# A change to a kernel

A Trainium2 kernel in Tile. Each change is traced through the code before it is run; then its result is given, and at the end why.

## The inputs

From the reference program:

~~~python
D_MODEL = 1024
BATCH = 1
SEQ = 512
DEPTH = 1
DEC_BATCH = 1
DEC_SEQ = 32
PAST_LEN = 256
CHUNK = 64
N_META = 16
D_FF = 2816
D_CONV = 1024
CONV_WIDTH = 3
N_HEADS = 16
QK_NOPE = 64
QK_ROPE = 32
QK_DIM = QK_NOPE + QK_ROPE
V_HEAD = 64
Q_LORA = 384
KV_LORA = 128
ROPE_THETA = 10000.0
RMS_EPS = 1e-6
Q_BLOCK = 128
NEG_INF = -1e30
COL_SIZES = (D_CONV, D_CONV, D_CONV, Q_LORA, KV_LORA, QK_ROPE, D_MODEL, D_MODEL)
D_IN_ALL = sum(COL_SIZES)
kernel_name = "hybrid_shortconv_mla_macaron_stream_step"
_drawn_inputs = setup_inputs
def setup_inputs(seed: int = 0) -> dict:
    key = jax.random.key(seed)
    ks = jax.random.split(key, 32)
    f32 = jnp.float32
    def nrm(k, shape, scale):
        return jax.random.normal(k, shape, f32) * scale
    def gain(k, dim):
        return 1.0 + 0.02 * jax.random.normal(k, (DEPTH, dim), f32)
    return {
        "x_prompt": nrm(ks[0], (BATCH, SEQ, D_MODEL), 1.0),
        "x_sample": nrm(ks[1], (DEC_BATCH, DEC_SEQ, D_MODEL), 1.0),
        "cache_conv": nrm(ks[2], (DEPTH, DEC_BATCH, CONV_WIDTH - 1, D_CONV), 1.0),
        "cache_kv_latent": nrm(ks[3], (DEPTH, DEC_BATCH, PAST_LEN, KV_LORA), 1.0),
        "cache_k_rope": nrm(ks[4], (DEPTH, DEC_BATCH, PAST_LEN, QK_ROPE), 1.0),
        "meta_tokens": nrm(ks[5], (N_META, D_MODEL), 1.0),
        "ffn1_norm": gain(ks[6], D_MODEL),
        "ffn1_w_gate": nrm(ks[7], (DEPTH, D_MODEL, D_FF), D_MODEL ** -0.5),
        "ffn1_w_up": nrm(ks[8], (DEPTH, D_MODEL, D_FF), D_MODEL ** -0.5),
        "ffn1_w_down": nrm(ks[9], (DEPTH, D_FF, D_MODEL), D_FF ** -0.5),
        "mix_norm": gain(ks[10], D_MODEL),
        "w_in_all": nrm(ks[11], (DEPTH, D_MODEL, D_IN_ALL), D_MODEL ** -0.5),
        "conv_w": nrm(ks[12], (DEPTH, CONV_WIDTH, D_CONV), CONV_WIDTH ** -0.5),
        "w_conv_out": nrm(ks[13], (DEPTH, D_CONV, D_MODEL), D_CONV ** -0.5),
        "q_a_norm": gain(ks[14], Q_LORA),
        "w_uq": nrm(ks[15], (DEPTH, Q_LORA, N_HEADS * QK_DIM), Q_LORA ** -0.5),
        "kv_a_norm": gain(ks[16], KV_LORA),
        "w_ukv": nrm(ks[17], (DEPTH, KV_LORA, N_HEADS * (QK_NOPE + V_HEAD)), KV_LORA ** -0.5),
        "q_norm": gain(ks[18], QK_DIM),
        "k_norm": gain(ks[19], QK_DIM),
        "w_mla_out": nrm(ks[20], (DEPTH, N_HEADS * V_HEAD, D_MODEL), (N_HEADS * V_HEAD) ** -0.5),
        "w_out_all": nrm(ks[21], (DEPTH, D_MODEL, D_MODEL), D_MODEL ** -0.5),
        "ffn2_norm": gain(ks[22], D_MODEL),
        "ffn2_w_gate": nrm(ks[23], (DEPTH, D_MODEL, D_FF), D_MODEL ** -0.5),
        "ffn2_w_up": nrm(ks[24], (DEPTH, D_MODEL, D_FF), D_MODEL ** -0.5),
        "ffn2_w_down": nrm(ks[25], (DEPTH, D_FF, D_MODEL), D_FF ** -0.5),
    }
def setup_inputs(seed=0):
    import zlib
    import numpy as np
    out = dict(_drawn_inputs(seed))
    spreads = {}
    factors = {'ffn1_norm': 4.803,
     'q_a_norm': 8.0,
     'kv_a_norm': 2.746,
     'q_norm': 8.0,
     'k_norm': 8.0,
     'ffn2_norm': 7.95,
     'cache_conv': 3.876}
    for name, (base, spread) in spreads.items():
        noise = np.random.default_rng([zlib.crc32(name.encode()), seed]).standard_normal(out[name].shape)
        drawn = base * np.exp(spread * noise) if base else spread * noise
        out[name] = __import__('jax').numpy.asarray(drawn.astype(out[name].dtype))
    for name, factor in factors.items():
        out[name] = (out[name] * factor).astype(out[name].dtype)
    return out
~~~

## The kernel

This version passes the check below.

~~~python
from contextlib import ExitStack
import numpy as np
import concourse.bacc as bacc
import concourse.bass as bass
import concourse.tile as tile
from concourse import mybir
from concourse._compat import with_exitstack
from concourse.bass_utils import run_bass_kernel_spmd
from concourse.masks import make_identity
F32 = mybir.dt.float32
F32R = mybir.dt.float32r
I32 = mybir.dt.int32
AF = mybir.ActivationFunctionType
ALU = mybir.AluOpType
AX = mybir.AxisListType
PSUM = bass.MemoryType.PSUM
DRAM = bass.MemoryType.DRAM
P = 128
D = 1024
KD = D // P
META, SAMP, SEQ, PAST = 16, 32, 512, 256
MS = META + SAMP
T = MS + SEQ
L = SAMP + SEQ
FF = 2816
NF = FF // P
HEADS, NOPE, ROPE, QK, VD = 16, 64, 32, 96, 64
HALF = ROPE // 2
QLORA, KVL = 384, 128
KQ = QLORA // P
EPS = 1e-6
CHUNK = 64
NQ = SEQ // P
G = 4
NG = HEADS // G
OB, OC, OV = 0, D, 2 * D
OQ = 3 * D
OKV = OQ + QLORA
OGC = OKV + KVL + ROPE
OGM = OGC + D
KEYS = PAST + SAMP + META + SEQ
KP = PAST + SAMP
QP = 96
QW = QP + SAMP + SEQ
NEG = -1e30
WMAX = 1152
@with_exitstack
def encoder_step(ctx: ExitStack, tc: tile.TileContext, i, o, dbg=None):
    nc = tc.nc
    V, S, PE, GP = nc.vector, nc.scalar, nc.tensor, nc.gpsimd
    def dma(out, in_):
        return nc.sync.dma_start(out, in_)
    def f(ap):
        return ap.bitcast(F32)
    gp = ctx.enter_context(tc.tile_pool(name="glob", bufs=1))
    wp = ctx.enter_context(tc.tile_pool(name="wts", bufs=3))
    dp = ctx.enter_context(tc.tile_pool(name="spill", bufs=1, space=DRAM))
    ident = gp.tile([P, P], F32, tag="ident", name="ident")
    make_identity(nc, ident)
    ones = gp.tile([P, 1], F32, tag="ones", name="ones")
    GP.memset(ones, 1.0)
    cT = gp.tile([P, 72], F32, tag="cT", name="cT")
    gkv = gp.tile([P, KVL], F32, tag="gkv", name="gkv")
    cs = gp.tile([P, 5, 2, HALF], F32, tag="cs", name="cs")
    xh = gp.tile([P, KD, T], F32R, tag="xh", name="xh")
    xl = gp.tile([P, KD, T], F32R, tag="xl", name="xl")
    r1 = gp.tile([P, 5], F32, tag="r1", name="r1")
    r2 = gp.tile([P, 5], F32, tag="r2", name="r2")
    r3 = gp.tile([P, 5], F32, tag="r3", name="r3")
    gqk = gp.tile([P, 2], F32, tag="gqk", name="gqk")
    y_dram = dp.tile([KD, P, T], F32, tag="y_dram", name="y_dram")
    cy_dram = dp.tile([KD, P, L], F32, tag="cy_dram", name="cy_dram")
    at_dram = dp.tile([KD, P, L], F32, tag="at_dram", name="at_dram")
    G1, GM, G2, GQA, CW, CC = 0, 8, 16, 24, 27, 51
    def split(hi, lo, src):
        S.copy(hi, src)
        V.tensor_sub(lo, src, f(hi))
    def wblock(srcs):
        raw = wp.tile([P, WMAX], F32, tag="wr", name="wr")
        hi = wp.tile([P, WMAX], F32R, tag="wh", name="wh")
        lo = wp.tile([P, WMAX], F32R, tag="wl", name="wl")
        pos = 0
        views = []
        for src in srcs:
            k, c = src.shape[0] // P, src.shape[1]
            dma(
                raw[:, pos : pos + k * c].rearrange("p (k c) -> p k c", c=c),
                src.rearrange("(k p) c -> p k c", p=P),
            )
            views.append(
                tuple(
                    t[:, pos : pos + k * c].rearrange("p (k c) -> p k c", c=c)
                    for t in (hi, lo)
                )
            )
            pos += k * c
        split(hi[:, :pos], lo[:, :pos], raw[:, :pos])
        return views
    def mm3(out, a, b, start, stop):
        PE.matmul(out, a[0], b[0], start=start, stop=False)
        PE.matmul(out, a[0], b[1], start=False, stop=False)
        PE.matmul(out, a[1], b[0], start=False, stop=stop)
    def rsqrt(pool, out, v, n, tag):
        sh = list(v.shape)
        a = pool.tile(sh, F32, tag=tag + "a", name=tag + "a")
        b = pool.tile(sh, F32, tag=tag + "b", name=tag + "b")
        V.tensor_scalar(
            out.bitcast(I32), v.bitcast(I32), -0.5, 1597463007.0, op0=ALU.mult, op1=ALU.add
        )
        for _ in range(3):
            V.tensor_mul(a, out, out)
            V.scalar_tensor_tensor(b, a, -0.5, v, op0=ALU.mult, op1=ALU.mult)
            V.scalar_tensor_tensor(out, b, 1.5, out, op0=ALU.add, op1=ALU.mult)
    def spread(psum, rstd, R, n_ms, meta_first):
        for t in range(5):
            ps = psum.tile([P, 512], F32, tag="acc", name="spread")
            n = P if t < 4 else n_ms
            PE.matmul(
                ps[:, :n],
                rstd[:n, t : t + 1].to_broadcast([n, P]),
                ident[:n, :n],
                start=True,
                stop=True,
            )
            if t < 4:
                V.tensor_copy(R[:, MS + t * P : MS + (t + 1) * P], ps[:, :P])
            elif meta_first:
                V.tensor_copy(R[:, :MS], ps[:, :MS])
            else:
                V.tensor_copy(R[:, META:MS], ps[:, :SAMP])
                if n_ms > SAMP:
                    V.tensor_copy(R[:, :META], ps[:, SAMP:MS])
    def halves(ap, lo=0):
        n = (T - lo) // 2
        return ap[:, lo:].rearrange("p (h n) -> p h n", n=n)
    def ffn(pool, psum, wg, wu, wd, lo, y, R, chunks, done):
        n = (T - lo) // 2
        Rv = halves(R, lo)
        cols = [slice(lo + j * n, lo + (j + 1) * n) for j in range(2)]
        f0 = 0
        for c, nf in enumerate(chunks):
            ah = pool.tile([P, max(chunks), T], F32R, tag="ah", name="ah")
            al = pool.tile([P, max(chunks), T], F32R, tag="al", name="al")
            for j in range(nf):
                fc = slice((f0 + j) * P, (f0 + j + 1) * P)
                acc = []
                for w in (wg, wu):
                    ((wh, wl),) = wblock([w[:, fc]])
                    ps = psum.tile([P, 2, 512], F32, tag="acc", name="gu")
                    for k in range(KD):
                        for q in range(2):
                            mm3(
                                ps[:, q, :n],
                                (wh[:, k], wl[:, k]),
                                (xh[:, k, cols[q]], xl[:, k, cols[q]]),
                                k == 0,
                                k == KD - 1,
                            )
                    acc.append(ps)
                tg = pool.tile([P, 2, n], F32, tag="tg", name="tg", bufs=2)
                V.tensor_mul(tg, acc[0][:, :, :n], Rv)
                sg = pool.tile([P, 2, n], F32, tag="sg", name="sg", bufs=2)
                S.activation(sg, tg, AF.Silu)
                tu = pool.tile([P, 2, n], F32, tag="tu", name="tu", bufs=2)
                V.tensor_mul(tu, acc[1][:, :, :n], Rv)
                V.tensor_mul(tu, tu, sg)
                S.copy(halves(ah[:, j], lo), tu)
                V.tensor_sub(halves(al[:, j], lo), tu, f(halves(ah[:, j], lo)))
            for m in range(KD):
                ((wh, wl),) = wblock([wd[f0 * P : (f0 + nf) * P, m * P : (m + 1) * P]])
                ps = psum.tile([P, 2, 512], F32, tag="acc", name="dn")
                for j in range(nf):
                    for q in range(2):
                        mm3(
                            ps[:, q, :n],
                            (wh[:, j], wl[:, j]),
                            (ah[:, j, cols[q]], al[:, j, cols[q]]),
                            j == 0,
                            j == nf - 1,
                        )
                V.scalar_tensor_tensor(
                    halves(y[:, m], lo), ps[:, :, :n], 0.5, halves(y[:, m], lo),
                    op0=ALU.mult, op1=ALU.add,
                )
                if c == len(chunks) - 1:
                    done(m)
            f0 += nf
    def gained(m, ysrc, gain, lo, sq, tmp):
        g = cT[:, gain + m : gain + m + 1]
        S.activation(xh[:, m, lo:], ysrc, AF.Identity, scale=g)
        V.scalar_tensor_tensor(
            xl[:, m, lo:], ysrc, g, f(xh[:, m, lo:]), op0=ALU.mult, op1=ALU.subtract
        )
        if m == 0:
            GP.tensor_mul(sq[:, lo:], ysrc, ysrc)
        else:
            GP.tensor_mul(tmp[:, lo:], ysrc, ysrc)
            GP.tensor_add(sq[:, lo:], sq[:, lo:], tmp[:, lo:])
    def norm_stats(pool, psum, sq, rstd, meta):
        ps = psum.tile([P, 2, 512], F32, tag="acc", name="stat")[:, 0]
        ms = pool.tile([P, 5], F32, tag="ms", name="ms")
        V.memset(ms, 1.0)
        for t in range(4):
            PE.matmul(
                ps[:, t : t + 1], sq[:, MS + t * P : MS + (t + 1) * P], ones,
                start=True, stop=True,
            )
        if meta:
            sqm = pool.tile([P, MS], F32, tag="sqm", name="sqm")
            GP.tensor_copy(sqm[:, :SAMP], sq[:, META:MS])
            GP.tensor_copy(sqm[:, SAMP:], sq[:, :META])
            PE.matmul(ps[:MS, 4:5], sqm, ones, start=True, stop=True)
        else:
            PE.matmul(ps[:SAMP, 4:5], sq[:, META:MS], ones, start=True, stop=True)
        V.tensor_scalar(ms[:, :4], ps[:, :4], 1.0 / D, EPS, op0=ALU.mult, op1=ALU.add)
        n = MS if meta else SAMP
        V.tensor_scalar(ms[:n, 4:5], ps[:n, 4:5], 1.0 / D, EPS, op0=ALU.mult, op1=ALU.add)
        rsqrt(pool, rstd, ms, 5, "nr")
    def spread2(psum, rstd, R, n=MS):
        for t in range(5):
            if t % 2 == 0:
                ps = psum.tile([P, 2, 512], F32, tag="acc", name="spread")
            m = P if t < 4 else n
            PE.matmul(
                ps[:, t % 2, :m], rstd[:m, t : t + 1].to_broadcast([m, P]), ident[:m, :m],
                start=True, stop=True,
            )
            if t < 4:
                V.tensor_copy(R[:, MS + t * P : MS + (t + 1) * P], ps[:, t % 2, :P])
            else:
                V.tensor_copy(R[:, META:MS], ps[:, t % 2, :SAMP])
                if n > SAMP:
                    V.tensor_copy(R[:, :META], ps[:, t % 2, SAMP:MS])
    kvt = gp.tile([P, 5, KVL + ROPE], F32, tag="kvt", name="kvt")
    R1 = gp.tile([P, T], F32, tag="R", name="R1", bufs=2)
    with ExitStack() as es:
        pool = es.enter_context(tc.tile_pool(name="ffn1", bufs=1))
        y = pool.tile([P, KD, T], F32, tag="y", name="y")
        R2 = gp.tile([P, T], F32, tag="R", name="R2", bufs=2)
        yms = pool.tile([P, KD, MS], F32, tag="yms", name="yms")
        sq = pool.tile([P, T], F32, tag="sq", name="sq")
        tmp = pool.tile([P, T], F32, tag="sqt", name="sqt")
        with tc.tile_pool(name="ps0", bufs=8, space=PSUM) as psum:
            xp = pool.tile([P, 4, D], F32, tag="ah", name="xp")
            xm = pool.tile([P, D], F32, tag="al", name="xm")
            craw = pool.tile([P, P], F32, tag="craw", name="craw")
            for s, n, r in (
                (i["ffn1_norm"], 8, G1), (i["mix_norm"], 8, GM), (i["ffn2_norm"], 8, G2),
                (i["q_a_norm"], 3, GQA),
            ):
                dma(craw[r : r + n], s.rearrange("o (k p) -> (o k) p", p=P))
            dma(craw[CW : CW + 24], i["conv_w"].rearrange("o j (k p) -> (o j k) p", p=P))
            dma(craw[CC : CC + 16], i["cache_conv"].rearrange("o b j (k p) -> (o b j k) p", p=P))
            dma(xm[:META], i["meta_tokens"])
            dma(xm[META:MS], i["x_sample"][0])
            for t in range(4):
                dma(xp[:, t], i["x_prompt"][0, t * P : (t + 1) * P])
            qkr = pool.tile([2, QK], F32, tag="qkr", name="qkr")
            dma(qkr[0:1], i["q_norm"])
            dma(qkr[1:2], i["k_norm"])
            dma(gkv, i["kv_a_norm"].to_broadcast([P, KVL]))
            dma(cs, i["c_rope"])
            ps = psum.tile([P, 512], F32, tag="acc", name="pc")
            PE.transpose(ps[:, : CC + 16], craw[: CC + 16], ident[: CC + 16, : CC + 16])
            V.tensor_copy(cT[:, : CC + 16], ps[:, : CC + 16])
            ps = psum.tile([P, 512], F32, tag="acc", name="pc")
            PE.transpose(ps[:QK, :2], qkr, ident[:2, :2])
            V.tensor_copy(gqk[:QK], ps[:QK, :2])
            ss = pool.tile([P, 5], F32, tag="ss", name="ss")
            V.memset(ss, 1.0)
            for q in range(2):
                c0, c1 = ((0, 304), (304, 560))[q]
                for k in range(KD):
                    ps = psum.tile([P, 512], F32, tag="acc", name="px")
                    kc = slice(k * P, (k + 1) * P)
                    if q == 0:
                        PE.transpose(ps[:, :MS], xm[:MS, kc], ident[:MS, :MS])
                    for j in range(2):
                        t = 2 * q + j
                        off = MS + t * P - c0
                        PE.transpose(ps[:, off : off + P], xp[:, t, kc], ident)
                    src = ps[:, : c1 - c0]
                    g = cT[:, G1 + k : G1 + k + 1]
                    S.activation(xh[:, k, c0:c1], src, AF.Identity, scale=g)
                    V.scalar_tensor_tensor(
                        xl[:, k, c0:c1], src, g, f(xh[:, k, c0:c1]),
                        op0=ALU.mult, op1=ALU.subtract,
                    )
                    V.tensor_copy(y[:, k, c0:c1], src)
            for t in range(5):
                junk = pool.tile([P, D], F32, tag="junk", name="junk")
                src = xp[:, t] if t < 4 else xm[:MS]
                n = P if t < 4 else MS
                S.activation(junk[:n], src, AF.Square, accum_out=ss[:n, t : t + 1])
            ms = pool.tile([P, 5], F32, tag="ms", name="ms")
            V.tensor_scalar(ms, ss, 1.0 / D, EPS, op0=ALU.mult, op1=ALU.add)
            rsqrt(pool, r1, ms, 5, "nr")
            spread(psum, r1, R1, MS, True)
        with tc.tile_pool(name="ps1", bufs=4, space=PSUM) as psum:
            def done(m):
                dma(y_dram[m], y[:, m])
                V.tensor_copy(yms[:, m, :SAMP], y[:, m, META:MS])
                V.tensor_copy(yms[:, m, SAMP:], y[:, m, :META])
                gained(m, y[:, m], GM, 0, sq, tmp)
            ffn(
                pool, psum, i["ffn1_w_gate"][0], i["ffn1_w_up"][0], i["ffn1_w_down"][0],
                0, y, R1, (8, 8, 6), done,
            )
            norm_stats(pool, psum, sq, r2, True)
            wkv = pool.tile([P, KD, KVL + ROPE], F32, tag="wkv", name="wkv")
            dma(wkv, i["w_in_all"][0, :, OKV:OGC].rearrange("(k p) c -> p k c", p=P))
            for k in range(KD):
                V.tensor_scalar_mul(wkv[:, k], wkv[:, k], cT[:, GM + k : GM + k + 1])
            V.memset(kvt[:, 4], 0.0)
            for t in range(5):
                if t % 2 == 0:
                    ps = psum.tile([P, 2, 512], F32, tag="acc", name="kv")
                n = P if t < 4 else MS
                out = ps[:n, t % 2, : KVL + ROPE]
                for k in range(KD):
                    lhs = y[:, k, MS + t * P : MS + (t + 1) * P] if t < 4 else yms[:, k]
                    PE.matmul(out, lhs, wkv[:, k], start=k == 0, stop=k == KD - 1)
                S.copy(kvt[:n, t], out)
            spread2(psum, r2, R2)
    with ExitStack() as es:
        pool = es.enter_context(tc.tile_pool(name="mix", bufs=1))
        psum = es.enter_context(tc.tile_pool(name="ps2", bufs=3, space=PSUM))
        def acc():
            return psum.tile([P, 512], F32, tag="acc", name="acc")
        def tps():
            return psum.tile([P, 512], F32, tag="t", name="t")
        RR = pool.tile([P, T], F32, tag="RR", name="RR")
        GP.tensor_mul(RR, R2, R2)
        sqw = pool.tile([P, 7 * G * NOPE], F32, tag="sqw", name="sqw", bufs=1)
        kpe = pool.tile([P, 7, ROPE], F32, tag="kpe", name="kpe")
        pc = pool.tile([P, 2, KVL], F32, tag="pc", name="pc")
        dma(pc, i["cache_kv_latent"][0, 0].rearrange("(t p) c -> p t c", p=P))
        dma(kpe[:, 5:7], i["cache_k_rope"][0, 0].rearrange("(t p) c -> p t c", p=P))
        V.tensor_mul(kvt, kvt, r2[:, :, None].to_broadcast([P, 5, KVL + ROPE]))
        kv = kvt[:, :, :KVL]
        sqk = sqw[:, : 5 * KVL].rearrange("p (t c) -> p t c", c=KVL)
        V.tensor_mul(sqk, kv, kv)
        sk = pool.tile([P, 5], F32, tag="sk", name="sk")
        rk5 = pool.tile([P, 5], F32, tag="rk5", name="rk5")
        V.reduce_sum(sk, sqk, axis=AX.X)
        V.tensor_scalar(sk, sk, 1.0 / KVL, EPS, op0=ALU.mult, op1=ALU.add)
        rsqrt(pool, rk5, sk, 5, "kr")
        V.tensor_mul(kv, kv, rk5[:, :, None].to_broadcast([P, 5, KVL]))
        V.tensor_mul(kv, kv, gkv[:, None, :].to_broadcast([P, 5, KVL]))
        dma(o[3][0, 0, META:].rearrange("(t p) c -> p t c", p=P), kvt[:, :4, :KVL])
        dma(o[3][0, 0, :META], kvt[SAMP:MS, 4, :KVL])
        dma(o[6][0, 0], kvt[:SAMP, 4, :KVL])
        def rope(x1, x2, cos, sin, y1, y2, shape):
            n = int(np.prod(shape[1:]))
            tmp = []
            for j, (a, b) in enumerate(((x1, cos), (x2, sin), (x2, cos), (x1, sin))):
                t = pool.tile([P, 5 * G * HALF], F32, tag=f"rt{j}", name="rt")
                t = t[:, :n]
                if len(shape) == 4:
                    t = t.rearrange("p (a b c) -> p a b c", b=shape[2], c=shape[3])
                else:
                    t = t.rearrange("p (a c) -> p a c", c=shape[2])
                GP.tensor_mul(t, a, b)
                tmp.append(t)
            GP.tensor_sub(y1, tmp[0], tmp[1])
            GP.tensor_add(y2, tmp[2], tmp[3])
        rope(
            kvt[:, :, KVL : KVL + HALF], kvt[:, :, KVL + HALF :], cs[:, :, 0], cs[:, :, 1],
            kpe[:, :5, :HALF], kpe[:, :5, HALF:], [P, 5, HALF],
        )
        dma(o[4][0, 0, META:].rearrange("(t p) c -> p t c", p=P), kpe[:, :4])
        dma(o[4][0, 0, :META], kpe[SAMP:MS, 4])
        dma(o[7][0, 0], kpe[:SAMP, 4])
        ssr = pool.tile([P, 7], F32, tag="ssr", name="ssr")
        sqr = pool.tile([P, 7, ROPE], F32, tag="sqr", name="sqr")
        V.tensor_mul(sqr, kpe, kpe)
        V.reduce_sum(ssr, sqr, axis=AX.X)
        kvh = pool.tile([P, 7 * P], F32R, tag="kvh", name="kvh")
        kvl = pool.tile([P, 7 * P], F32R, tag="kvl", name="kvl")
        V.memset(f(kvh[:, 512:640]), 0.0)
        V.memset(f(kvl[:, 512:640]), 0.0)
        ps = tps()
        for t in range(4):
            PE.transpose(ps[:, t * P : (t + 1) * P], kvt[:, t, :KVL], ident)
        split(kvh[:, :512], kvl[:, :512], ps)
        ps = tps()
        PE.transpose(ps[:, :MS], kvt[:MS, 4, :KVL], ident[:MS, :MS])
        for t in range(2):
            PE.transpose(ps[:, P + t * P : P + (t + 1) * P], pc[:, t], ident)
        split(kvh[:, 512 : 512 + MS], kvl[:, 512 : 512 + MS], ps[:, :MS])
        split(kvh[:, 640:896], kvl[:, 640:896], ps[:, P : 3 * P])
        qh = pool.tile([P, KQ, L], F32R, tag="qh", name="qh")
        ql = pool.tile([P, KQ, L], F32R, tag="ql", name="ql")
        sqq = pool.tile([P, L], F32, tag="sqq", name="sqq")
        NL = L // 2
        for m in range(KQ):
            ((wh, wl),) = wblock([i["w_in_all"][0, :, OQ + m * P : OQ + (m + 1) * P]])
            g = cT[:, GQA + m : GQA + m + 1]
            for q in range(2):
                ps = acc()[:, :NL]
                c = slice(q * NL, (q + 1) * NL)
                x = slice(META + q * NL, META + (q + 1) * NL)
                for k in range(KD):
                    mm3(ps, (wh[:, k], wl[:, k]), (xh[:, k, x], xl[:, k, x]), k == 0, k == KD - 1)
                S.activation(qh[:, m, c], ps, AF.Identity, scale=g)
                V.scalar_tensor_tensor(
                    ql[:, m, c], ps, g, f(qh[:, m, c]), op0=ALU.mult, op1=ALU.subtract
                )
                if m == 0:
                    S.activation(sqq[:, c], ps, AF.Square)
                else:
                    S.activation(sqw[:, c], ps, AF.Square)
                    GP.tensor_add(sqq[:, c], sqq[:, c], sqw[:, c])
        ps = tps()
        for t in range(4):
            PE.matmul(
                ps[:, t : t + 1], sqq[:, SAMP + t * P : SAMP + (t + 1) * P], ones,
                start=True, stop=True,
            )
        PE.matmul(ps[:SAMP, 4:5], sqq[:, :SAMP], ones, start=True, stop=True)
        mq = pool.tile([P, 5], F32, tag="mq", name="mq")
        rq = pool.tile([P, 5], F32, tag="rq", name="rq")
        rq2 = pool.tile([P, 5], F32, tag="rq2", name="rq2")
        V.memset(mq, 1.0)
        V.scalar_tensor_tensor(
            mq[:, :4], ps[:, :4], 1.0 / QLORA, r2[:, :4], op0=ALU.mult, op1=ALU.mult
        )
        V.scalar_tensor_tensor(
            mq[:SAMP, 4:5], ps[:SAMP, 4:5], 1.0 / QLORA, r2[:SAMP, 4:5],
            op0=ALU.mult, op1=ALU.mult,
        )
        V.tensor_mul(mq, mq, r2)
        V.tensor_scalar_add(mq, mq, EPS)
        rsqrt(pool, rq, mq, 5, "kr")
        V.tensor_mul(rq, rq, r2)
        V.tensor_mul(rq2, rq, rq)
        gs = pool.tile([P, 1], F32, tag="gs", name="gs")
        V.scalar_tensor_tensor(
            gs[:QK], gqk[:QK, 0:1], QK ** -0.5, gqk[:QK, 1:2], op0=ALU.mult, op1=ALU.mult
        )
        KR = QK + 4
        kTh = pool.tile([P, KEYS], F32R, tag="kTh", name="kTh")
        kTl = pool.tile([P, KEYS], F32R, tag="kTl", name="kTl")
        qTh = pool.tile([P, QW], F32R, tag="qTh", name="qTh")
        qTl = pool.tile([P, QW], F32R, tag="qTl", name="qTl")
        cm = sqw[QK:KR, : KEYS + QW]
        dma(cm, i["c_mask"])
        S.copy(kTh[QK:KR], cm[:, :KEYS])
        S.copy(qTh[QK:KR], cm[:, KEYS:])
        V.memset(f(kTl[QK:KR]), 0.0)
        V.memset(f(qTl[QK:KR]), 0.0)
        V.memset(f(qTh[:QK, :QP]), 0.0)
        V.memset(f(qTl[:QK, :QP]), 0.0)
        NV = [META + (t + 1) * P for t in range(NQ)]
        PO = [sum(NV[:t]) + 32 * t for t in range(NQ)]
        pw = pool.tile([P, sum(NV) + 32 * NQ], F32, tag="pw", name="pw")
        for t in range(NQ):
            GP.memset(pw[:, PO[t] : PO[t] + 32], 0.0)
        NT = [512, 384, 256, 256]
        pTh = [pool.tile([P, n], F32R, tag=f"pTh{j}", name="pTh") for j, n in enumerate(NT)]
        pTl = [pool.tile([P, n], F32R, tag=f"pTl{j}", name="pTl") for j, n in enumerate(NT)]
        V.memset(f(pTh[3][:, :P]), 0.0)
        V.memset(f(pTl[3][:, :P]), 0.0)
        pMh = pool.tile([P, 512], F32R, tag="pMh", name="pMh")
        pMl = pool.tile([P, 512], F32R, tag="pMl", name="pMl")
        def expand(g):
            ((u0h, u0l),) = wblock([i["w_uq"][0, : 2 * P, g * G * QK : (g + 1) * G * QK]])
            (u1h, u1l), (kwh, kwl) = wblock(
                [
                    i["w_uq"][0, 2 * P :, g * G * QK : (g + 1) * G * QK],
                    i["w_ukv"][0, :, g * G * P : (g + 1) * G * P],
                ]
            )
            K = pool.tile([P, 7, G, QK], F32, tag="K", name="K")
            Vh = pool.tile([P, 7, G, VD], F32R, tag="Vh", name="Vh")
            Vl = pool.tile([P, 7, G, VD], F32R, tag="Vl", name="Vl")
            for t in range(7):
                ps = acc()
                c = slice(t * P, (t + 1) * P)
                mm3(ps, (kvh[:, c], kvl[:, c]), (kwh[:, 0], kwl[:, 0]), True, True)
                ps = ps.rearrange("p (h c) -> p h c", c=P)
                S.copy(K[:, t, :, :NOPE], ps[:, :, :NOPE])
                split(Vh[:, t], Vl[:, t], ps[:, :, NOPE:])
            sq = sqw.rearrange("p (t h c) -> p t h c", h=G, c=NOPE)
            GP.tensor_mul(sq, K[:, :, :, :NOPE], K[:, :, :, :NOPE])
            vk = pool.tile([P, 7, G], F32, tag="vk", name="vk")
            rk = pool.tile([P, 7, G], F32, tag="rk", name="rk")
            V.reduce_sum(vk, sq, axis=AX.X)
            V.tensor_add(vk, vk, ssr[:, :, None].to_broadcast([P, 7, G]))
            V.tensor_scalar(vk, vk, 1.0 / QK, EPS, op0=ALU.mult, op1=ALU.add)
            rsqrt(pool, rk, vk, 7 * G, "ka")
            V.tensor_mul(
                K[:, :, :, :NOPE], K[:, :, :, :NOPE],
                rk[:, :, :, None].to_broadcast([P, 7, G, NOPE]),
            )
            V.tensor_mul(
                K[:, :, :, NOPE:], kpe[:, :, None, :].to_broadcast([P, 7, G, ROPE]),
                rk[:, :, :, None].to_broadcast([P, 7, G, ROPE]),
            )
            Q = pool.tile([P, 5, G, QK], F32, tag="Q", name="Q")
            for t in range(5):
                ps = acc()[:, : G * QK]
                c = slice(SAMP + t * P, SAMP + (t + 1) * P) if t < 4 else slice(0, P)
                for k in range(KQ):
                    w = (u0h[:, k], u0l[:, k]) if k < 2 else (u1h[:, 0], u1l[:, 0])
                    mm3(ps, (qh[:, k, c], ql[:, k, c]), w, k == 0, k == KQ - 1)
                S.copy(Q[:, t], ps.rearrange("p (h c) -> p h c", c=QK))
            sqv = pool.tile([P, 5 * G * QK], F32, tag="sqv", name="sqv")
            sq = sqv.rearrange("p (t h c) -> p t h c", h=G, c=QK)
            GP.tensor_mul(sqv, Q.rearrange("p t h c -> p (t h c)"), Q.rearrange("p t h c -> p (t h c)"))
            vq = pool.tile([P, 5, G], F32, tag="vq", name="vq")
            rr = pool.tile([P, 5, G], F32, tag="rr", name="rr")
            V.reduce_sum(vq, sq, axis=AX.X)
            V.scalar_tensor_tensor(
                vq, vq, 1.0 / QK, rq2[:, :, None].to_broadcast([P, 5, G]),
                op0=ALU.mult, op1=ALU.mult,
            )
            V.tensor_scalar_add(vq, vq, EPS)
            rsqrt(pool, rr, vq, 5 * G, "qa")
            V.tensor_mul(rr, rr, rq[:, :, None].to_broadcast([P, 5, G]))
            V.tensor_mul(Q, Q, rr[:, :, :, None].to_broadcast([P, 5, G, QK]))
            rope(
                Q[:, :, :, NOPE : NOPE + HALF], Q[:, :, :, NOPE + HALF :],
                cs[:, :, 0, None, :].to_broadcast([P, 5, G, HALF]),
                cs[:, :, 1, None, :].to_broadcast([P, 5, G, HALF]),
                Q[:, :, :, NOPE : NOPE + HALF], Q[:, :, :, NOPE + HALF :], [P, 5, G, HALF],
            )
            return K, Vh, Vl, Q
        def head(h, K, Vh, Vl, Q, at, pS):
            pk = acc()
            for t in range(4):
                PE.transpose(pk[:QK, t * P : (t + 1) * P], K[:, t, h], ident)
            ck = slice(KP + META, KEYS)
            S.activation(kTh[:QK, ck], pk[:QK], AF.Identity, scale=gs[:QK])
            V.scalar_tensor_tensor(
                kTl[:QK, ck], pk[:QK], gs[:QK], f(kTh[:QK, ck]), op0=ALU.mult, op1=ALU.subtract
            )
            pk = acc()
            for t in range(2):
                PE.transpose(pk[:QK, t * P : (t + 1) * P], K[:, 5 + t, h], ident)
            PE.transpose(pk[:QK, PAST : PAST + MS], K[:MS, 4, h], ident[:MS, :MS])
            e = PAST + MS
            PE.transpose(pk[:QK, e : e + SAMP], Q[:SAMP, 4, h], ident[:SAMP, :SAMP])
            S.activation(kTh[:QK, :e], pk[:QK, :e], AF.Identity, scale=gs[:QK])
            V.scalar_tensor_tensor(
                kTl[:QK, :e], pk[:QK, :e], gs[:QK], f(kTh[:QK, :e]),
                op0=ALU.mult, op1=ALU.subtract,
            )
            cq = slice(QP, QP + SAMP)
            split(qTh[:QK, cq], qTl[:QK, cq], pk[:QK, e : e + SAMP])
            pk = acc()
            for t in range(4):
                PE.transpose(pk[:QK, t * P : (t + 1) * P], Q[:, t, h], ident)
            cq = slice(QP + SAMP, QW)
            split(qTh[:QK, cq], qTl[:QK, cq], pk[:QK])
            nm = pool.tile([P, 5], F32, tag="nm", name="nm", bufs=2)
            sm = pool.tile([P, 5], F32, tag="sm", name="sm", bufs=2)
            inv = pool.tile([P, 5], F32, tag="inv", name="inv", bufs=2)
            def score(out, q0, k0, n):
                mm3(
                    out,
                    (qTh[:KR, q0 : q0 + P], qTl[:KR, q0 : q0 + P]),
                    (kTh[:KR, k0 : k0 + n], kTl[:KR, k0 : k0 + n]),
                    True,
                    True,
                )
            def soft(col, src, dst, rows=slice(0, P)):
                V.tensor_reduce(
                    nm[rows, col : col + 1], src, axis=AX.XY if len(src.shape) == 3 else AX.X,
                    op=ALU.max, negate=True,
                )
                S.activation(
                    dst, src, AF.Exp, bias=nm[rows, col : col + 1], accum_out=sm[rows, col : col + 1]
                )
            ps = psum.tile([P, 2, 512], F32, tag="s", name="s", bufs=1)
            q0 = QP + SAMP
            score(ps[:, 0, :192], q0, KP, 192)
            score(ps[:, 0, 192 : 192 + NV[1]], q0 + P, KP, NV[1])
            score(ps[:, 1, : NV[2]], q0 + 2 * P, KP, NV[2])
            def pv(t):
                return pw[:, PO[t] + 32 : PO[t] + 32 + NV[t]]
            soft(0, ps[:, 0, : NV[0]], pv(0))
            soft(1, ps[:, 0, 192 : 192 + NV[1]], pv(1))
            soft(2, ps[:, 1, : NV[2]], pv(2))
            ps = psum.tile([P, 2, 512], F32, tag="s", name="s", bufs=1)
            n = NV[3] // 2
            for j in range(2):
                score(ps[:, j, :n], q0 + 3 * P, KP + j * n, n)
            soft(3, ps[:, :, :n], pv(3).rearrange("p (j n) -> p j n", n=n))
            V.reciprocal(inv[:, :4], sm[:, :4])
            for t in range(NQ):
                V.tensor_scalar_mul(pv(t), pv(t), inv[:, t : t + 1])
            rows = slice(SAMP * h, SAMP * (h + 1))
            ps = tps()
            score(ps[:, :KP], QP - SAMP * h, 0, KP)
            soft(4, ps[rows, :KP], pS[rows], rows)
            V.reciprocal(inv[rows, 4:5], sm[rows, 4:5])
            V.tensor_scalar_mul(pS[rows], pS[rows], inv[rows, 4:5])
            ps = tps()
            for t in range(NQ):
                PE.transpose(ps[:MS, t * P : (t + 1) * P], pw[:, PO[t] : PO[t] + MS], ident)
            split(pMh[:MS], pMl[:MS], ps[:MS])
            for j in range(NQ):
                ps = tps()
                for t in range(j, NQ):
                    a = PO[t] + MS + j * P
                    PE.transpose(ps[:, (t - j) * P : (t - j + 1) * P], pw[:, a : a + P], ident)
                n = (NQ - j) * P
                z = NT[j] - n
                split(pTh[j][:, z:], pTl[j][:, z:], ps[:, :n])
            ov = tps()
            c = slice((h // 2) * 2, (h // 2) * 2 + 2)
            def vv(t, rows=slice(0, P)):
                return tuple(
                    v[rows, t, c].rearrange("p h c -> p (h c)") for v in (Vh, Vl)
                )
            mr = slice(SAMP, MS)
            for j in range(NQ):
                mm3(ov[:, 512 - NT[j] :], vv(j), (pTh[j], pTl[j]), j == 0, False)
            mm3(ov, vv(4, mr), (pMh[mr], pMl[mr]), False, True)
            half = slice((h % 2) * VD, (h % 2 + 1) * VD)
            V.tensor_copy(at[half, h // 2, SAMP:], ov[half])
        def sample_values(Vh, Vl, at, pS):
            ps = tps()
            for j in range(2):
                PE.transpose(ps[:, j * P : (j + 1) * P], pS[:, j * P : (j + 1) * P], ident)
            PE.transpose(ps[:SAMP, 2 * P : 3 * P], pS[:, 2 * P :], ident)
            sh = pool.tile([P, 3, P], F32R, tag="sTh", name="sTh")
            sl = pool.tile([P, 3, P], F32R, tag="sTl", name="sTl")
            split(sh[:, :2], sl[:, :2], ps[:, : 2 * P].rearrange("p (j c) -> p j c", c=P))
            split(sh[:SAMP, 2], sl[:SAMP, 2], ps[:SAMP, 2 * P : 3 * P])
            ov = tps()
            for j, (t, n) in enumerate(((5, P), (6, P), (4, SAMP))):
                mm3(
                    ov[:, : G * VD],
                    (sh[:n, j], sl[:n, j]),
                    tuple(v[:n, t].rearrange("p h c -> p (h c)") for v in (Vh, Vl)),
                    j == 0,
                    j == 2,
                )
            so = pool.tile([P, G * VD], F32, tag="so", name="so")
            S.copy(so, ov[:, : G * VD])
            ps = tps()
            for j in range(2):
                PE.transpose(ps[:, j * P : (j + 1) * P], so[:, j * P : (j + 1) * P], ident)
            for h in range(G):
                half = slice((h % 2) * VD, (h % 2 + 1) * VD)
                a = (h // 2) * P + h * SAMP
                V.tensor_copy(at[half, h // 2, :SAMP], ps[half, a : a + SAMP])
        for g in range(NG):
            K, Vh, Vl, Q = expand(g)
            at = pool.tile([P, G // 2, L], F32, tag="at", name="at")
            pS = pool.tile([P, KP], F32, tag="pS", name="pS")
            for h in range(G):
                head(h, K, Vh, Vl, Q, at, pS)
            sample_values(Vh, Vl, at, pS)
            for j in range(G // 2):
                dma(at_dram[g * (G // 2) + j], at[:, j])
        ncv = pool.tile([P, 4, KD], F32, tag="ncv", name="ncv")
        NC = (T - META + 4) // 2
        C0 = META - 4
        EX = SEQ + 2 + SAMP + 2
        for c in range(KD):
            def project(off, lo, n):
                ((wh, wl),) = wblock([i["w_in_all"][0, :, off + c * P : off + (c + 1) * P]])
                for q in range(2):
                    ps = acc()[:, :n]
                    x = slice(lo + q * n, lo + (q + 1) * n)
                    for k in range(KD):
                        mm3(ps, (wh[:, k], wl[:, k]), (xh[:, k, x], xl[:, k, x]), k == 0, k == KD - 1)
                    yield q, ps, x
            c1 = pool.tile([P, 2 * NC], F32, tag="c1", name="c1")
            for q, ps, x in project(OC, C0, NC):
                V.tensor_mul(c1[:, q * NC : (q + 1) * NC], ps, RR[:, x])
            ext = pool.tile([P, EX], F32, tag="ext", name="ext")
            GP.tensor_copy(
                ext[:, SEQ + 2 : SEQ + 4],
                cT[:, CC : CC + 16].rearrange("p (j k) -> p j k", k=KD)[:, :, c],
            )
            for q, ps, x in project(OV, C0, NC):
                b = q * NC
                if q == 0:
                    V.tensor_mul(ext[:, :2], ps[:, 2:4], c1[:, 2:4])
                    V.tensor_mul(ext[:, SEQ + 4 :], ps[:, 4 : 4 + SAMP], c1[:, 4 : 4 + SAMP])
                    V.tensor_mul(
                        ext[:, 2 : 2 + NC - 36], ps[:, 36:], c1[:, 36:NC]
                    )
                else:
                    V.tensor_mul(ext[:, 2 + NC - 36 : 2 + SEQ], ps, c1[:, NC:])
            GP.tensor_copy(ncv[:, 0:2, c], ext[:, SEQ : SEQ + 2])
            GP.tensor_copy(ncv[:, 2:4, c], ext[:, EX - 2 : EX])
            cv = pool.tile([P, EX - 2], F32, tag="cv", name="cv")
            taps = [cT[:, CW + 8 * j + c : CW + 8 * j + c + 1] for j in range(3)]
            S.activation(cv, ext[:, : EX - 2], AF.Identity, scale=taps[0])
            for j in (1, 2):
                V.scalar_tensor_tensor(
                    cv, ext[:, j : j + EX - 2], taps[j], cv, op0=ALU.mult, op1=ALU.add
                )
            b1 = pool.tile([P, L], F32, tag="b1", name="b1")
            for q, ps, x in project(OB, META, NL):
                V.tensor_mul(b1[:, q * NL : (q + 1) * NL], ps, R2[:, x])
            GP.tensor_mul(b1[:, :SAMP], b1[:, :SAMP], cv[:, SEQ + 2 :])
            GP.tensor_mul(b1[:, SAMP:], b1[:, SAMP:], cv[:, :SEQ])
            dma(cy_dram[c], b1)
        ps = tps()
        PE.transpose(ps[: 4 * KD, :P], ncv.rearrange("p j c -> p (j c)"), ident)
        nco = pool.tile([4 * KD, P], F32, tag="nco", name="nco")
        V.tensor_copy(nco, ps[: 4 * KD, :P])
        for j in range(2):
            dma(o[2][0, 0, j].rearrange("(c p) -> c p", p=P), nco[j * KD : (j + 1) * KD])
            dma(o[5][0, 0, j].rearrange("(c p) -> c p", p=P), nco[(2 + j) * KD : (3 + j) * KD])
    with ExitStack() as es:
        yp = es.enter_context(tc.tile_pool(name="y2", bufs=1))
        y = yp.tile([P, KD, T], F32, tag="y", name="y")
        R3 = gp.tile([P, T], F32, tag="R", name="R3", bufs=2)
        NL = L // 2
        with ExitStack() as es2:
            pool = es2.enter_context(tc.tile_pool(name="late", bufs=1))
            psum = es2.enter_context(tc.tile_pool(name="ps3", bufs=4, space=PSUM))
            sq = pool.tile([P, T], F32, tag="sq", name="sq")
            tmp = pool.tile([P, T], F32, tag="sqt", name="sqt")
            def reload(src):
                hi = pool.tile([P, KD, L], F32R, tag="vh", name="vh")
                lo = pool.tile([P, KD, L], F32R, tag="vl", name="vl")
                for k in range(KD):
                    raw = pool.tile([P, L], F32, tag="raw", name="raw", bufs=3)
                    dma(raw, src[k])
                    split(hi[:, k], lo[:, k], raw)
                return hi, lo
            def project(w, ops, off):
                ((wh, wl),) = wblock([w])
                ps = psum.tile([P, 2, 512], F32, tag="acc", name="late")
                for k in range(KD):
                    for q in range(2):
                        x = slice(off + q * NL, off + (q + 1) * NL)
                        mm3(
                            ps[:, q, :NL], (wh[:, k], wl[:, k]),
                            (ops[0][:, k, x], ops[1][:, k, x]), k == 0, k == KD - 1,
                        )
                return ps[:, :, :NL]
            def gate(off, m):
                ps = project(i["w_in_all"][0, :, off + m * P : off + (m + 1) * P], (xh, xl), META)
                sg = pool.tile([P, 2, NL], F32, tag="sg", name="sg", bufs=3)
                V.tensor_mul(sg, ps, halves(R2, META))
                S.activation(sg, sg, AF.Sigmoid)
                return sg
            cb = pool.tile([P, KD, L], F32, tag="cb", name="cb")
            ops = reload(cy_dram)
            for m in range(KD):
                sg = gate(OGC, m)
                ps = project(i["w_conv_out"][0, :, m * P : (m + 1) * P], ops, 0)
                V.tensor_mul(cb[:, m].rearrange("p (h n) -> p h n", n=NL), ps, sg)
            ops = reload(at_dram)
            mh = pool.tile([P, KD, L], F32R, tag="mh", name="mh")
            ml = pool.tile([P, KD, L], F32R, tag="ml", name="ml")
            for m in range(KD):
                sg = gate(OGM, m)
                ps = project(i["w_mla_out"][0, :, m * P : (m + 1) * P], ops, 0)
                V.tensor_mul(sg, ps, sg)
                sgf = sg.rearrange("p h n -> p (h n)")
                GP.tensor_add(sgf, sgf, cb[:, m])
                split(mh[:, m], ml[:, m], sgf)
            for m in range(KD):
                ps = project(i["w_out_all"][0, :, m * P : (m + 1) * P], (mh, ml), 0)
                yo = pool.tile([P, L], F32, tag="yo", name="yo", bufs=2)
                dma(yo, y_dram[m, :, META:])
                V.tensor_add(
                    halves(y[:, m], META), ps, yo.rearrange("p (h n) -> p h n", n=NL)
                )
                gained(m, y[:, m, META:], G2, META, sq, tmp)
            norm_stats(pool, psum, sq, r3, False)
            spread2(psum, r3, R3, SAMP)
        with ExitStack() as es2:
            pool = es2.enter_context(tc.tile_pool(name="ffn2", bufs=1))
            psum = es2.enter_context(tc.tile_pool(name="ps4", bufs=4, space=PSUM))
            def done(m):
                ps = psum.tile([P, 2, 512], F32, tag="acc", name="yt")
                for t in range(4):
                    PE.transpose(
                        ps[:, 0, t * P : (t + 1) * P], y[:, m, MS + t * P : MS + (t + 1) * P], ident
                    )
                PE.transpose(ps[:SAMP, 1, :P], y[:, m, META:MS], ident)
                ot = pool.tile([P, 4, P], F32, tag="ot", name="ot", bufs=2)
                os = pool.tile([SAMP, P], F32, tag="os", name="os", bufs=2)
                S.copy(ot, ps[:, 0].rearrange("p (t c) -> p t c", c=P))
                V.tensor_copy(os, ps[:SAMP, 1, :P])
                mc = slice(m * P, (m + 1) * P)
                dma(o[0][0, :, mc].rearrange("(t p) c -> p t c", p=P), ot)
                dma(o[1][0, :, mc], os)
            ffn(
                pool, psum, i["ffn2_w_gate"][0], i["ffn2_w_up"][0], i["ffn2_w_down"][0],
                META, y, R3, (8, 8, 6), done,
            )
_OUTS = [
    (1, SEQ, D), (1, SAMP, D), (1, 1, 2, D), (1, 1, META + SEQ, KVL), (1, 1, META + SEQ, ROPE),
    (1, 1, 2, D), (1, 1, SAMP, KVL), (1, 1, SAMP, ROPE),
]
def constants():
    inv = (10000.0 ** (-np.arange(HALF, dtype=np.float64) / HALF)).astype(np.float32)
    pos = np.zeros((P, 5), np.float32)
    for t in range(4):
        pos[:, t] = META + t * P + np.arange(P)
    pos[:SAMP, 4] = META + PAST + np.arange(SAMP)
    pos[SAMP:MS, 4] = np.arange(META)
    ang = (pos[:, :, None] * inv).astype(np.float64)
    c_rope = np.stack([np.cos(ang), np.sin(ang)], axis=2).astype(np.float32)
    mask = np.zeros((4, KEYS + QW), np.float32)
    for t in range(NQ):
        k0 = KP + META + t * P + CHUNK
        mask[t, k0 : k0 + CHUNK] = NEG
        q0 = KEYS + QP + SAMP + t * P
        mask[t, q0 : q0 + CHUNK] = 1.0
    return {"c_rope": c_rope, "c_mask": mask}
def build(inputs, debug=False):
    nc = bacc.Bacc("TRN2", target_bir_lowering=False, num_devices=1, dynamic_dma_scratch_size=1024)
    arrays, ins = {}, {}
    for name, a in list(inputs.items()) + list(constants().items()):
        a = np.ascontiguousarray(a)
        arrays[f"in_{name}_dram"] = a
        ap = nc.dram_tensor(
            f"in_{name}_dram", a.shape, mybir.dt.from_np(a.dtype), kind="ExternalInput"
        ).ap()
        ins[name] = ap
    outs = [
        nc.dram_tensor(f"out_{n}_dram", s, F32, kind="ExternalOutput").ap()
        for n, s in enumerate(_OUTS)
    ]
    dbg = None
    if debug:
        dbg = nc.dram_tensor("dbg", (KD, P, T), F32, kind="ExternalOutput").ap()
    with tile.TileContext(nc) as tc:
        encoder_step(tc, ins, outs, dbg)
    return nc, arrays
def kernel(**inputs):
    nc, arrays = build(inputs)
    r = run_bass_kernel_spmd(nc, [arrays], core_ids=[0])
    return tuple(r.results[0][f"out_{n}_dram"] for n in range(len(_OUTS)))
~~~

## The check

Each version is built for the chip and then run in the instruction-level simulator with its race detector on. The run must end, and the outputs must be finite and agree with the reference within bounds. A version can fail by a data race, a semaphore race, a deadlock, NaN or inf, wrong values, a read of memory that it has not written, or a refusal by the build. The simulator fills memory that was never written with NaN and refuses most reads of bytes that still belong to an earlier tile. Tile gives a tile its slot at its first write; tiles of one tag take their slots in the order in which the code first writes them, while other ready work may be reordered; a deadlock over slots is found when the kernel is built.

## Change 1, to the kernel above

~~~diff
--- before.py
+++ after.py
@@ -43,7 +43,7 @@
 QP = 96
 QW = QP + SAMP + SEQ
 NEG = -1e30
-WMAX = 1152
+WMAX = 1024
 @with_exitstack
 def encoder_step(ctx: ExitStack, tc: tile.TileContext, i, o, dbg=None):
     nc = tc.nc
@@ -75,10 +75,11 @@
     def split(hi, lo, src):
         S.copy(hi, src)
         V.tensor_sub(lo, src, f(hi))
-    def wblock(srcs):
-        raw = wp.tile([P, WMAX], F32, tag="wr", name="wr")
-        hi = wp.tile([P, WMAX], F32R, tag="wh", name="wh")
-        lo = wp.tile([P, WMAX], F32R, tag="wl", name="wl")
+    def wblock(srcs, pool=None, n=WMAX, bufs=3):
+        pool = pool or wp
+        raw = pool.tile([P, n], F32, tag="wr", name="wr", bufs=bufs)
+        hi = pool.tile([P, n], F32R, tag="wh", name="wh", bufs=bufs)
+        lo = pool.tile([P, n], F32R, tag="wl", name="wl", bufs=bufs)
         pos = 0
         views = []
         for src in srcs:
@@ -326,9 +327,11 @@
         pool = es.enter_context(tc.tile_pool(name="mix", bufs=1))
         psum = es.enter_context(tc.tile_pool(name="ps2", bufs=3, space=PSUM))
         def acc():
-            return psum.tile([P, 512], F32, tag="acc", name="acc")
+            return psum.tile([P, 512], F32, tag="acc", name="acc", bufs=2)
+        def facc():
+            return psum.tile([P, 512], F32, tag="f", name="f", bufs=2)
         def tps():
-            return psum.tile([P, 512], F32, tag="t", name="t")
+            return psum.tile([P, 512], F32, tag="t", name="t", bufs=2)
         RR = pool.tile([P, T], F32, tag="RR", name="RR")
         GP.tensor_mul(RR, R2, R2)
         sqw = pool.tile([P, 7 * G * NOPE], F32, tag="sqw", name="sqw", bufs=1)
@@ -464,12 +467,15 @@
         pMh = pool.tile([P, 512], F32R, tag="pMh", name="pMh")
         pMl = pool.tile([P, 512], F32R, tag="pMl", name="pMl")
         def expand(g):
-            ((u0h, u0l),) = wblock([i["w_uq"][0, : 2 * P, g * G * QK : (g + 1) * G * QK]])
+            ((u0h, u0l),) = wblock(
+                [i["w_uq"][0, : 2 * P, g * G * QK : (g + 1) * G * QK]], pool, 896, 1
+            )
             (u1h, u1l), (kwh, kwl) = wblock(
                 [
                     i["w_uq"][0, 2 * P :, g * G * QK : (g + 1) * G * QK],
                     i["w_ukv"][0, :, g * G * P : (g + 1) * G * P],
-                ]
+                ],
+                pool, 896, 1,
             )
             K = pool.tile([P, 7, G, QK], F32, tag="K", name="K")
             Vh = pool.tile([P, 7, G, VD], F32R, tag="Vh", name="Vh")
@@ -664,7 +670,7 @@
             def project(off, lo, n):
                 ((wh, wl),) = wblock([i["w_in_all"][0, :, off + c * P : off + (c + 1) * P]])
                 for q in range(2):
-                    ps = acc()[:, :n]
+                    ps = facc()[:, :n]
                     x = slice(lo + q * n, lo + (q + 1) * n)
                     for k in range(KD):
                         mm3(ps, (wh[:, k], wl[:, k]), (xh[:, k, x], xl[:, k, x]), k == 0, k == KD - 1)
~~~

### Trace

1. The diff, hunk by hunk.
 - `WMAX` goes from 1152 to 1024: the widths of tags `wr`, `wh`, `wl` in pool `wts`.
 - `wblock` takes `pool`, `n`, `bufs`. Its defaults keep `wts`, 1024 and 3 slots.
 - In the mix phase, `acc()` and `tps()` get `bufs=2`. A new `facc()` uses PSUM tag `f`, `bufs=2`.
 - `expand(g)` calls both of its `wblock`s with `pool, 896, 1`: tags `wr`, `wh`, `wl` in pool `mix`, one slot each.
 - `project` in the convolution loop takes its PSUM tile from `facc()`.

2. Do the remaining default callers fit 1024 columns? `wblock([w[:, fc]])` has k=8, c=128, so 1024. The down projection has `nf` of 8, 8, 6, so 1024, 1024, 768. The `OQ`, gate, `w_conv_out`, `w_mla_out`, `w_out_all` and convolution blocks are 8*128 = 1024. All of them fit exactly.

3. Do the `expand` blocks fit 896? The first has 256 rows and `G * QK` = 384 columns: k=2, 768 columns. The second has 384 from `w_uq[0, 2 * P :]` (k=1) plus 512 from `w_ukv` (k=1): 896. The split covers `[:pos]`, so every column read later is written. Widths close.

4. PSUM banks of `ps2`. `acc` takes 2, `f` takes 2, `t` takes 2, and `s` is `[P, 2, 512]` F32 with `bufs=1`, which is 4 KiB or 2 banks. The total is 8, and the Trainium skill's PSUM page gives 8 banks of 2 KiB per partition. It was 3+3+2 = 8 before. This fits with nothing left over.

5. Can two slots of `t` or `acc` be too few? In `head`, each `pk = acc()` is evacuated before the next is needed. For `tps()`, `ps` is split into `pTh[j]`, `pTl[j]`, and `ov = tps()` is first written after those. At most two `t` tiles are in use, and no reader of an older one waits on a newer one. In `project`, each yielded `ps` is consumed in the loop body before the generator resumes. These rotations close.

6. SBUF in the mix phase, in bytes per partition, with small tiles rounded to 32.
 - `glob`: xh+xl 35840, R 4480, kvt 3200, ident 512, gkv 512, cs 640, cT 288, ones, gqk and r1 to r3 160. Sum 45632.
 - `wts`: 9*1024*4 = 36864 (was 41472).
 - `mix`, first part: RR 2240, sqw 7168, kpe 896, pc 1024, sk, rk5 and rsqrt scratch 128, rt0 to rt3 5120, ssr+sqr 928, kvh+kvl 7168, qh+ql 13056, sqq 2176, mq, rq, rq2 and gs 128. Sum 40032.
 - kTh+kTl 6528, qTh+qTl 5120, pw 5888, pTh+pTl 11264, pMh+pMl 4096. Sum 32896, running 72928.
 - K 10752, Vh+Vl 14336, vk, rk and scratch 512, Q+sqv 15360, vq, rr and scratch 384, nm, sm, inv 192. Sum 41536, running 114464.
 - at 4352, pS 1152, sTh+sTl 3072, so 1024, ncv 128, c1 2208, ext 2208, cv 2208, b1 2176, nco 512. Sum 19040, running 133504.
 - New `wr`, `wh`, `wl`: 3*896*4 = 10752. Running 144256.
 Total 45632+36864+144256 = 226752. The SBUF page gives 229376 active bytes. The build sets `dynamic_dma_scratch_size=1024`; taking that as the reserve leaves 228352. The sum fits by about 1600 bytes, a thin but positive margin.

7. What happens to the one-slot weight tags inside a single `expand(g)`? Take g=0.
 - First `wblock`: `raw` A is written by DMA, `S.copy(hi, src)` writes `wh` tile A and `V.tensor_sub(lo, ...)` writes `wl` tile A. Their views are `u0h`, `u0l`.
 - Second `wblock`: `raw` B needs the `wr` slot. Raw A's last reader is the first split, so that slot frees. This part closes.
 - The second `S.copy(hi, src)` is the first write of `wh` tile B, so it needs the only `wh` slot. That slot frees only after every reader of tile A.

8. Who reads tile A last? The Q loop has `w = (u0h[:, k], u0l[:, k]) if k < 2 else (u1h[:, 0], u1l[:, 0])`. Tile A is read at t=0 k=0,1 and so on up to t=4 k=0,1, in code that comes after the second `wblock`. The release of A thus waits on the t=4 matmuls. The same holds for `wl`, whose reads are `b[1]` in `mm3`.

9. Can reordering of ready work finish all of A's readers before B is written? Each `ps = acc()[:, : G * QK]` is one accumulation group over k=0,1,2, and k=2 reads `u1h`, `u1l`, which are tile B. Tag `acc` has two slots. Tiles of one tag are first written in code order, so the seven K-loop tiles come before the Q tiles. The first of them is written by `mm3(ps, (kvh[:, c], kvl[:, c]), (kwh[:, 0], kwl[:, 0]), True, True)`. Its operand `kwh` is a view of tile B, so it cannot start without B's split.

10. The cycle at g=0: the B write of `wh` waits for the release of A. That release waits for the Q matmuls at t=0..4. Those need `acc` tiles that follow the K-loop's `acc` tiles, and the K-loop matmuls wait for the B write. Even with the K loop set aside, Q's t=2 needs an `acc` slot held by t=0, whose k=2 product needs `u1h` from B. Every schedule contains the cycle.

11. Did the earlier form avoid this? With `wts` at three slots, A and B were live in different slots. Two live tiles now share a tag with one slot, so the cycle comes from `bufs` = 1 in the two `expand` calls.

12. Could it show as stale data instead? The slot is not handed to B while A still has pending readers, so no overwrite of `u0h` takes place. The scheduler runs out of ready instructions while the kernel is built.

13. Weighing. Widths, banks and rotations close, and the space sum closes with a thin margin. That margin leaves a small chance of a space refusal. The one certain fault is the wait on `wh` (and `wl`) in the first `expand(0)`, where the second weight block needs the slot of the first while the first has readers behind the second. The forecast is a deadlock over slots, found at build.

Verdict before the run: it deadlocks (chance of passing: 2 in 100).

### Result

The version deadlocked.

~~~text
DeadlockException: Deadlock detected!
Tile wr_5265 (needed by I-5268, InstDMACopy from kernel.py::52) is waiting for a slot of tag 'wr' (without tag= or offset=, a tile's tag is its name) of pool 'mix' (bufs=1); all of that tag's slots are held by wr_4626.
Tile wh_4627 (needed by I-4631, InstTensorCopy from kernel.py::76) is waiting for a slot of tag 'wh' (without tag= or offset=, a tile's tag is its name) of pool 'mix' (bufs=1); all of that tag's slots are held by wh_4621.
Tile wh_8944 (needed by I-8947, InstTensorCopy from kernel.py::76) is waiting for a slot of tag 'wh' (without tag= or offset=, a tile's tag is its name) of pool 'wts' (bufs=3); all of that tag's slots are held by wh_8772, wh_8830, wh_8886.
Tile wr_9113 (needed by I-9116, InstDMACopy from kernel.py::52) is waiting for a slot of tag 'wr' (without tag= or offset=, a tile's tag is its name) of pool 'wts' (bufs=3); all of that tag's slots are held by wr_8943, wr_8999, wr_9057.
If the tiles on a line above must be live at the same time, raise bufs= for their tag or give some of them another tag.
  line 841, in kernel: nc, arrays = build(inputs)
  line 837, in build: with tile.TileContext(nc) as tc:
~~~

## Trying a fix

Steps 7 to 10 found this. wh_4627 is the second block's `hi` in `expand(0)`, and its holder wh_4621 is the first's. wr_5265, waiting on wr_4626, is likely the next group's first block. The two lines on pool 'wts' look like later work queued behind 'mix'. By step 6's total, a second 896-column slot set does not fit.

~~~diff
--- before.py
+++ after.py
@@ -76,7 +76,7 @@
         S.copy(hi, src)
         V.tensor_sub(lo, src, f(hi))
-    def wblock(srcs, pool=None, n=WMAX, bufs=3):
+    def wblock(srcs, pool=None, n=WMAX, bufs=3, rt="wr"):
         pool = pool or wp
-        raw = pool.tile([P, n], F32, tag="wr", name="wr", bufs=bufs)
+        raw = pool.tile([P, n], F32, tag=rt, name="wr", bufs=bufs)
         hi = pool.tile([P, n], F32R, tag="wh", name="wh", bufs=bufs)
         lo = pool.tile([P, n], F32R, tag="wl", name="wl", bufs=bufs)
@@ -468,13 +468,6 @@
         pMl = pool.tile([P, 512], F32R, tag="pMl", name="pMl")
         def expand(g):
-            ((u0h, u0l),) = wblock(
-                [i["w_uq"][0, : 2 * P, g * G * QK : (g + 1) * G * QK]], pool, 896, 1
-            )
-            (u1h, u1l), (kwh, kwl) = wblock(
-                [
-                    i["w_uq"][0, 2 * P :, g * G * QK : (g + 1) * G * QK],
-                    i["w_ukv"][0, :, g * G * P : (g + 1) * G * P],
-                ],
-                pool, 896, 1,
+            ((kwh, kwl),) = wblock(
+                [i["w_ukv"][0, :, g * G * P : (g + 1) * G * P]], pool, KQ * G * QK, 1, "sqv"
             )
             K = pool.tile([P, 7, G, QK], F32, tag="K", name="K")
@@ -504,4 +497,7 @@
                 rk[:, :, :, None].to_broadcast([P, 7, G, ROPE]),
             )
+            ((uh, ul),) = wblock(
+                [i["w_uq"][0, :, g * G * QK : (g + 1) * G * QK]], pool, KQ * G * QK, 1, "sqv"
+            )
             Q = pool.tile([P, 5, G, QK], F32, tag="Q", name="Q")
             for t in range(5):
@@ -509,6 +505,5 @@
                 c = slice(SAMP + t * P, SAMP + (t + 1) * P) if t < 4 else slice(0, P)
                 for k in range(KQ):
-                    w = (u0h[:, k], u0l[:, k]) if k < 2 else (u1h[:, 0], u1l[:, 0])
-                    mm3(ps, (qh[:, k, c], ql[:, k, c]), w, k == 0, k == KQ - 1)
+                    mm3(ps, (qh[:, k, c], ql[:, k, c]), (uh[:, k], ul[:, k]), k == 0, k == KQ - 1)
                 S.copy(Q[:, t], ps.rearrange("p (h c) -> p h c", c=QK))
             sqv = pool.tile([P, 5 * G * QK], F32, tag="sqv", name="sqv")
~~~

Each group now has two blocks with disjoint lives: the `w_ukv` block ends with the K loop, and the whole `w_uq` block of 3*384 = 1152 columns follows. Their raw tiles borrow the 1920-column slot of `sqv`, which is written only after the Q loop. Step 6's total becomes 226752 - 10752 + 9216 = 225216, leaving 3136 bytes under 228352. The remaining risk is a space miscount or a second fault that the deadlock hid; both look small. Chance of passing: 87 in 100.

The patched version passed the check.

The run confirms that splitting the weights by use, `w_ukv` for the K loop and the whole of `w_uq` for the Q loop, ends the deadlock; the patched version was not run on a chip. The patch cures the fault. It gives up the raw tiles' own slot in `mix`: they share `sqv`, so the next group's raw load waits for this group's `sqv` readers. The `w_uq` split also waits for the K loop. The pass does not prove the byte total.

## Why change 1 failed

The deciding rule, from the section on the check and the message, is that a slot is not reused while its tile has pending readers, and that one tag's tiles are first written in code order. Two tiles of one tag therefore cannot share one slot when a reader of the first also depends, directly or through another tag's order, on the second. Before the change, the three slots of pool `wts` protected these lines.

On a chip. The build stops while the instructions are being ordered, so no program exists and nothing reaches a chip.

The trace in hindsight. The forecast was right. Steps 7 to 10 decided it. The message bears out step 7's point that raw A frees: the second block's raw tile did obtain its slot. Step 2 is false in its closing words "All of them fit exactly": the last down projection is 768 of 1024 columns, which fits with 256 spare, as the step's own figures show. Step 6 rests on a guess, "taking that as the reserve". The deadlock does not settle the exact size of its margin, and neither does the patched version, which by the same count needs 1536 bytes less. The two-slot PSUM tags that step 5 closes are unchanged in the patched version, which passed.

To carry over. When a change moves tiles to a tag with one slot, list every allocation of that tag in code order and find each tile's readers. If any of them also depends, directly or through another tag's order, on the next tile, one slot deadlocks.
